# A change to a kernel

A Trainium2 kernel in raw Bass. Each change is traced through the code before it is run; then its result is given, and at the end why.

## The inputs

From the reference program:

~~~python
D_MODEL = 1024
BATCH = 1
SEQ = 256
DEPTH = 1
HEAD_DIM = 64
N_HEADS = D_MODEL // HEAD_DIM
MOBA_HEADS = N_HEADS // 2
DIL_HEADS = N_HEADS - MOBA_HEADS
MOBA_WIDTH = MOBA_HEADS * HEAD_DIM
DIL_WIDTH = DIL_HEADS * HEAD_DIM
MIX_WIDTH = MOBA_WIDTH + DIL_WIDTH
IN_WIDTH = 3 * MIX_WIDTH
MOBA_BLOCK = 256
MOBA_TOPK = 3
MOBA_Q_CHUNK = 32
DIL_PAIRS = ((128, 1), (512, 4), (2048, 16))
DIL_BLOCK = 128
REL_BUCKETS = 32
REL_MAX_EXACT = 16
REL_MAX_DIST = 2048
PEER_HEADS = 8
PEER_N_KEYS = 128
PEER_N_EXPERTS = PEER_N_KEYS * PEER_N_KEYS
PEER_TOPK = 16
PEER_DK = 128
PEER_CHUNK = 128
DEEPNORM_ALPHA = (2 * DEPTH) ** 0.25
DEEPNORM_BETA = (8 * DEPTH) ** -0.25
LN_EPS = 1e-5
NEG_INF = -1e30
kernel_name = "hybrid_moba_dilated_peer_block"
_drawn_inputs = setup_inputs
def setup_inputs(seed: int = 0) -> dict:
    key = jax.random.key(seed)
    ks = jax.random.split(key, 17)
    f32 = jnp.float32
    def nrm(k, shape, s):
        return jax.random.normal(k, shape, f32) * s
    beta = DEEPNORM_BETA
    col_scale = jnp.concatenate([
        jnp.ones((2 * MOBA_WIDTH,), f32), jnp.full((MOBA_WIDTH,), beta, f32),
        jnp.ones((2 * DIL_WIDTH,), f32), jnp.full((DIL_WIDTH,), beta, f32)])
    return {
        "x": nrm(ks[0], (BATCH, SEQ, D_MODEL), 1.0),
        "c": nrm(ks[1], (BATCH, D_MODEL), 1.0),
        "w_ada": nrm(ks[2], (DEPTH, D_MODEL, 6 * D_MODEL), 0.2 * D_MODEL ** -0.5),
        "b_ada": nrm(ks[3], (DEPTH, 6 * D_MODEL), 0.01),
        "w_in": nrm(ks[4], (DEPTH, D_MODEL, IN_WIDTH), D_MODEL ** -0.5) * col_scale,
        "rel_bias": nrm(ks[5], (N_HEADS, REL_BUCKETS), 0.2),
        "gn_moba": 1.0 + nrm(ks[6], (DEPTH, MOBA_WIDTH), 0.02),
        "gn_dil": 1.0 + nrm(ks[7], (DEPTH, DIL_WIDTH), 0.02),
        "w_out": nrm(ks[8], (DEPTH, MIX_WIDTH, D_MODEL), beta * MIX_WIDTH ** -0.5),
        "ln1_g": 1.0 + nrm(ks[9], (DEPTH, D_MODEL), 0.02),
        "ln1_b": nrm(ks[10], (DEPTH, D_MODEL), 0.02),
        "w_q_peer": nrm(ks[11], (DEPTH, D_MODEL, PEER_HEADS * PEER_DK), D_MODEL ** -0.5),
        "sub_keys": nrm(ks[12], (DEPTH, 2, PEER_N_KEYS, PEER_DK // 2), (PEER_DK // 2) ** -0.5),
        "peer_u": nrm(ks[13], (DEPTH, PEER_N_EXPERTS, D_MODEL), beta * D_MODEL ** -0.5),
        "peer_v": nrm(ks[14], (DEPTH, PEER_N_EXPERTS, D_MODEL), beta),
        "ln2_g": 1.0 + nrm(ks[15], (DEPTH, D_MODEL), 0.02),
        "ln2_b": nrm(ks[16], (DEPTH, D_MODEL), 0.02),
    }
def setup_inputs(seed=0):
    import zlib
    import numpy as np
    out = dict(_drawn_inputs(seed))
    spreads = {}
    factors = {'gn_moba': 11.416, 'gn_dil': 12.071, 'ln2_g': 8.351, 'ln2_b': 8.225}
    for name, (base, spread) in spreads.items():
        noise = np.random.default_rng([zlib.crc32(name.encode()), seed]).standard_normal(out[name].shape)
        drawn = base * np.exp(spread * noise) if base else spread * noise
        out[name] = __import__('jax').numpy.asarray(drawn.astype(out[name].dtype))
    for name, factor in factors.items():
        out[name] = (out[name] * factor).astype(out[name].dtype)
    return out
~~~

## The kernel

This version passes the check below. Parts that the changes do not touch are left out, as marked.

~~~python
import math
from contextlib import ExitStack
import numpy as np
import concourse.bass as bass
from concourse import mybir
F32 = mybir.dt.float32
I32 = mybir.dt.int32
U32 = mybir.dt.uint32
ALU = mybir.AluOpType
ACT = mybir.ActivationFunctionType
AX = mybir.AxisListType
P = 128
D = 1024
T = 256
NT = T // P
KC = D // P
HD = 64
NH = 16
CH = 512
BUCKETS = 32
ROW = 384
MASKED = -1e30
ALPHA = 2.0 ** 0.25
EPS = 1e-5
SCALE = HD ** -0.5
PH = 8
NK = 128
TOPK = 16
SLOTS = PH * TOPK
PAIR = 2 * TOPK
TURNS = SLOTS // PAIR
RING = 8
WRING = 4
TAKEN = -3e38
DIAGS = 4
PIECES = 12
EXP_PIECE = 7
STREAM = [("ada", 0), ("ada", 2), ("in", 0), ("ada", 1), ("ada", 3), ("in", 1), ("ada", 4), ("ada", 5), ("ada", 6), ("in", 2),
          ("in", 3), ("in", 4), ("ada", 7), ("ada", 8), ("in", 5), ("ada", 9), ("ada", 10), ("out", 1), ("out", 0), ("q", 0),
          ("ada", 11), ("q", 1)]
LN_PLACE, MOD_PLACE = 4, 5
W_PLACES = [0, 1, LN_PLACE, 2, 3, MOD_PLACE, 3, 1, 2, 0, 3, LN_PLACE, 1, 2, 1, 3, 2, LN_PLACE, 2, 3, 1]
W_ROUND = [W_PLACES[:n].count(place) for n, place in enumerate(W_PLACES)]
W_ORDER = [0, 2, 1, 3, 4, 5, 6, 7, 8, 9, 10, 11]
NARROW = [6, 7, 0, 1, 2, 3]
WIDE = [4, 5] + NARROW
WIDE_FROM = 36
G1, SH2, SC2, G2 = range(4)
UNITS = [(0, 0, 0, 0), (0, 0, 1, 0), (0, 1, 0, 0), (0, 1, 1, 0), (1, 1, 0, 0), (1, 1, 0, 1), (1, 1, 1, 0), (1, 1, 1, 1),
         (1, 0, 0, 0), (1, 0, 0, 1), (1, 0, 1, 0), (1, 0, 1, 1)]
FIRST = (0, 1)
PLAN = (
    [("wsum", 0), ("bias",), ("modp", 0), ("qkz", 0, 0), ("qkz", 0, 1), ("qkz", 1, 0), ("qkz", 1, 1), ("wsum", 2), ("modc", 0), ("qkh", 0, 0), ("qkh", 0, 1), ("wsum", 1), ("modp", 1),
     ("qkh", 1, 0), ("wsum", 3), ("modc", 1), ("qkh", 1, 1), ("qk", 0, 0), ("qk", 0, 1), ("qk", 1, 0), ("qk", 1, 1), ("wsum", 4)]
    + [("tflip", j) for j in range(8)]
    + [("wsum", 5), ("wsum", 6), ("S", 0), ("S", 1), ("v", 0, 0), ("Tr", 0), ("Tr", 1), ("wsum", 7), ("qk", 2, 0), ("PV", 0), ("PV", 1),
       ("modrow", 0), ("madd", 0), ("modrow", 1), ("madd", 1), ("qk", 2, 1), ("yT", 0, 0), ("modrow", 2), ("wsum", 8), ("madd", 2),
       ("qk", 3, 0), ("modrow", 3), ("madd", 3), ("qk", 3, 1), ("wsum", 9), ("S", 2), ("S", 3), ("modrow", 4), ("madd", 4),
       ("v", 1, 0), ("wsum", 10), ("Tr", 2), ("Tr", 3), ("modrow", 5), ("wo", 0, 0, 1), ("madd", 5), ("PV", 2), ("PV", 3), ("ny", 0),
       ("wo", 0, 0, 0), ("yT", 0, 1), ("xa", 0), ("modrow", 6), ("wo", 0, 1, 1), ("wo", 0, 1, 0), ("rows2",), ("madd", 6), ("ln1a", 0),
       ("v", 1, 1), ("ln1b", 0), ("hT", 0, 0), ("hT", 0, 1), ("S", 4), ("S", 5), ("q", 0, 0), ("Tr", 4),
       ("s", 0, 0, 0), ("s", 0, 0, 1), ("Tr", 5), ("q", 0, 1), ("s", 0, 1, 0), ("s", 0, 1, 1), ("PV", 4), ("PV", 5), ("v", 0, 1)]
)
PLAN = PLAN[:-3] + [("piece", 0, j) for j in range(PIECES)] + [("free", 1)] + PLAN[-3:] + [("free", 2), ("wsum", 11), ("modrow", 7), ("madd", 7), ("free", 3)]
HEAD1 = [(0,), (1, 2), (3,), (4, 5), (6,), (7,), (8,), (9, 10), (11,)]
BESIDE = {
    1: [("S", 6), ("S", 7)], 3: [("Tr", 6), ("Tr", 7)], 5: [("PV", 6), ("PV", 7)], 7: [("yT", 1, 1)],
    8: [("S", 8), ("S", 9)], 10: [("Tr", 8), ("Tr", 9)], 12: [("PV", 8), ("PV", 9)],
    15: [("S", 10), ("S", 11)], 17: [("Tr", 10), ("Tr", 11)], 19: [("PV", 10), ("PV", 11)], 20: [("ny", 1)], 21: [("yT", 1, 0)],
    22: [("wo", 1, 1, 1)], 24: [("wo", 1, 1, 0)], 25: [("xa", 1)], 26: [("wo", 1, 0, 1)], 28: [("wo", 1, 0, 0)], 29: [("free", 4), ("ln1a", 1)],
    31: [("ln1b", 1)], 32: [("q", 0, 2)], 34: [("s", 0, 2, 0)], 35: [("s", 0, 2, 1)], 37: [("hT", 1, 0)], 38: [("hT", 1, 1)],
    44: [("q", 0, 3)], 46: [("s", 0, 3, 0)], 47: [("s", 0, 3, 1)], 48: [("x1", 0)], 52: [("q", 1, 2)], 56: [("x1", 1)],
    60: [("q", 1, 3)], 68: [("q", 1, 0)], 76: [("q", 1, 1)],
} | {84 + 2 * i + z: [("s", 1, i, z)] for i in range(4) for z in range(2)}
def gather_steps(i):
    turn, s = divmod(i, TOPK)
    out = [("dot", i)]
    if i < len(HEAD1):
        out += [("piece", 1, j) for j in HEAD1[i]]
    head, j = divmod(i - TOPK // 2, TOPK)
    if head >= 0 and head + 2 < NT * PH and j < PIECES:
        out += [("piece", head + 2, j)]
    out += BESIDE.get(i, [])
    if i >= SLOTS:
        out += {SLOTS + 3: [("ln2a", 0)], SLOTS + 7: [("ln2b", 0)], SLOTS + 10: [("ln2c", 0, n) for n in range(2)]}.get(i, [])
    return out + [("slot", i)]
PLAN += [step for i in range(NT * SLOTS) for step in gather_steps(i)]
PLAN += [("ln2a", 1), ("ln2b", 1), ("ln2c", 1, 0), ("ln2c", 1, 1)]
CHUNK = {key: n for n, key in enumerate(STREAM)}
STEP_BANKS = 6
NO_FILL = ("qkz", "qkh", "modp", "ny", "xa", "rows2", "ln1a", "ln1b", "x1", "piece", "madd", "wsum", "free", "dot", "slot", "ln2a", "ln2b", "ln2c")
FILLS = [s for s in PLAN if s[0] not in NO_FILL]
LATE = [("wo", 0, 1, n) for n in range(2)]
PLACE = {s: (n % STEP_BANKS, n // STEP_BANKS) for n, s in enumerate(s for s in FILLS if s not in LATE)}
PLACE |= {s: (STEP_BANKS + n % 2, n // 2) for n, s in enumerate(LATE)}
RING_AT = [(NARROW[i % len(NARROW)] if i < WIDE_FROM else WIDE[(i - WIDE_FROM) % RING]) for i in range(NT * SLOTS)]
RING_ROUND = [RING_AT[:i].count(r) for i, r in enumerate(RING_AT)]
RING_BEFORE = [max((j for j in range(i) if RING_AT[j] == r), default=None) for i, r in enumerate(RING_AT)]
def unit_heads(u):
    t, g, par, half = UNITS[u]
    b0, n = (0, 4) if t == 0 else (2 * half, 2)
    return b0, n, 8 * g + 4 * par + b0
class Steps:
    def __init__(self, eng, sem):
        self.eng, self.sem, self.n = eng, sem, 0
    def then(self, ins):
        ins.then_inc(self.sem, 1)
        self.n = self.n + 1
    def settle(self):
        self.eng.wait_ge(self.sem, self.n)
def build(nc, A, out):
    ctx = ExitStack()
    with ctx:
        def sb(name, shape, dt=F32):
            return ctx.enter_context(nc.sbuf_tensor(name, shape, dt))
        def sem(name):
            return ctx.enter_context(nc.semaphore(name))
        ring = sb("ring", [P, RING, 2 * D])
        wring = ring[:].rearrange("p r c -> p (r c)").rearrange("p (w k n) -> p w k n", w=WRING, k=KC)
        xT_y = sb("xT_y", [P, KC * T])
        xT = xT_y[:].rearrange("p (k t) -> p k t", k=KC)
        y = xT_y[:].rearrange("p (t c) -> p t c", t=NT)
        hT_yT = sb("hT_yT", [P, KC * T])
        hT = hT_yT[:].rearrange("p (k t) -> p k t", k=KC)
        x = sb("x", [P, NT, D])
        QT_h2T = sb("QT_h2T", [P, KC * T])
        QT = QT_h2T[:].rearrange("p (b t) -> p b t", b=KC)
        h2T = [part.rearrange("p (k c) -> p k c", k=KC) for part in (xT_y[:, 0:D], QT_h2T[:, D:2 * D])]
        KT_qT = sb("KT_qT", [P, KC * T])
        KT = KT_qT[:].rearrange("p (b t) -> p b t", b=KC)
        qT = KT_qT[:].rearrange("p (t h c) -> p t h c", t=NT, h=PH)
        V_x1 = sb("V_x1", [P, NT, D])
        H_s = sb("H_s", [P, NH * T])
        hankel = H_s[:].rearrange("p (h k) -> p h k", h=NH)
        yT = [part.rearrange("p (k c) -> p k c", k=KC) for part in (H_s[:, D:2 * D], hT_yT[:, 0:D])]
        scores = H_s[:].rearrange("p (t h z n) -> p t h z n", t=NT, h=PH, z=2)
        T_h2 = sb("T_h2", [P, NH * T])
        toep = T_h2[:].rearrange("p (h k) -> p h k", h=NH)
# ... lines 139 to 143 left out
        places = [wring[:, n] for n in range(WRING)] + [tile[:].rearrange("p r (k n) -> p (r k) n", n=CH) for tile in (lnw, mod)]
        ln1 = H_s[:, NT * D:].rearrange("p (r c) -> p r c", r=2)
        halves = {"high": (T_h2[:, NT * D:], H_s[:, NT * D:])}
        acc = sb("acc", [P, 4, CH])
        probs = sb("probs", [P, 4 * CH])
# ... lines 149 to 162 left out
        badac = sb("badac", [P, 2 * KC])
        modc = sb("modc", [P, 2 * KC])
        gn = sb("gn", [P, KC])
        skT = sb("skT", [P, NK])
        epsc = sb("epsc", [P, 1])
# ... lines 168 to 193 left out
        bank = [ctx.enter_context(nc.psum_tensor(f"bank{i}", [P, CH], F32))[:] for i in range(8)]
# ... lines 195 to 197 left out
        c_in, badac_in, bias_in, xT_in, consts_in, x_in, rows_in, ln1_in, gnsk_in = (sem(n) for n in (
            "c_in", "badac_in", "bias_in", "xT_in", "consts_in", "x_in", "rows_in", "ln1_in", "gnsk_in"))
# ... lines 200 to 211 left out
        slot_in = [sem(f"slot_in{i}") for i in range(RING)]
        ring_free, slot_done = sem("ring_free"), sem("slot_done")
        dots_ready, diag_ready = sem("dots_ready"), sem("diag_ready")
        f_taken, out_ready, out_done = sem("f_taken"), sem("out_ready"), sem("out_done")
        def tile_sum(t):
            return (bank[STEP_BANKS:], bank[:2])[t]
        def filled(eng, step):
            b, n = PLACE[step]
            eng.wait_ge(bank_full[b], n + 1)
            return bank[b]
        def freed(step):
            return bank_free[PLACE[step][0]]
        def settle_bank(eng, step):
            b, n = PLACE[step]
            eng.wait_ge(bank_free[b], n + 1)
        def arrived(eng, n, z):
            eng.wait_ge(w_in[W_PLACES[n]][z], 16 * (W_ROUND[n] + 1))
        def chunk(eng, key):
            n = CHUNK[key]
            arrived(eng, n, 0)
            arrived(eng, n, 1)
            return places[W_PLACES[n]]
        def query_weights(eng, t, i):
            if t == 0 and i < 2:
                return lambda k, w=chunk(eng, ("q", 0)): w[:, k, :]
            part = "low" if i < 2 else "high"
            eng.wait_ge(wq_in[part], 32)
            w = [half.rearrange("p (k n) -> p k n", n=CH) for half in halves[part]]
            return lambda k: w[k // (KC // 2)][:, k % (KC // 2), :]
        def query_T(t, i):
            return qT_first[i] if t == 0 and i < 2 else qT[:, t, 2 * i:2 * i + 2]
        def summed(eng, c):
            eng.wait_ge(acc_ready, W_ORDER.index(c) + 1)
        block = ctx.enter_context(nc.Block())
        @block.sync
        def _(sp):
            sp.dma_start(cin[:], A["c"]).then_inc(c_in, 16)
            def load(key, halves=(0, 1)):
                n = CHUNK[key]
                src = A["w"][n].rearrange("p (k n) -> p k n", k=KC)
                for z in halves:
                    half = slice(KC // 2 * z, KC // 2 * (z + 1))
                    sp.dma_start(places[W_PLACES[n]][:, half], src[:, half]).then_inc(w_in[W_PLACES[n]][z], 16)
            load(("ada", 0))
            load(("ada", 2))
            sp.dma_start(xT, A["xT"].rearrange("p (k t) -> p k t", k=KC)).then_inc(xT_in, 16)
            load(("in", 0), (0,))
            load(("ada", 1))
            load(("ada", 3))
            load(("in", 1), (0,))
            load(("in", 0), (1,))
            load(("in", 1), (1,))
            summed(sp, 2)
            summed(sp, 3)
            load(("ada", 4))
            load(("ada", 5))
            load(("ada", 6))
            load(("in", 2))
            summed(sp, 4)
            load(("in", 3))
            filled(sp, ("qk", 0, 1))
            load(("in", 4))
            summed(sp, 5)
            load(("ada", 7))
            filled(sp, ("qk", 1, 1))
            sp.dma_start(mod[:].rearrange("p r c -> p (r c)"), A["b_ada_r"].broadcast_to([P, 4 * D])).then_inc(rows_in, 16)
            summed(sp, 6)
            load(("ada", 8))
            summed(sp, 7)
            load(("in", 5))
            sp.dma_start(x[:], A["x"].rearrange("(t p) c -> p t c", p=P)).then_inc(x_in, 16)
            sp.dma_start(gn[:], A["gn"]).then_inc(gnsk_in, 16)
            sp.dma_start(skT[:], A["skT"]).then_inc(gnsk_in, 16)
            filled(sp, ("qk", 2, 1))
            load(("ada", 9))
            filled(sp, ("tflip", 7))
            sp.dma_start(ln1.rearrange("p r c -> p (r c)"), A["ln"][:, 0:2 * D].broadcast_to([P, 2 * D])).then_inc(ln1_in, 16)
            summed(sp, 8)
            load(("ada", 10))
            filled(sp, ("qk", 3, 1))
            load(("out", 1))
            summed(sp, 10)
            load(("out", 0))
            load(("q", 0))
            filled(sp, ("v", 1, 1))
            load(("ada", 11))
            def load_half(part, z):
                n = CHUNK[("q", 1 if part == "high" else 0)]
                sp.dma_start(halves[part][z], A["w"][n, :, 2 * D * z:2 * D * z + 2 * D]).then_inc(wq_in[part], 16)
            sp.wait_ge(rows2_ready, 1)
            load_half("high", 1)
            settle_bank(sp, ("S", 7))
            load_half("high", 0)
            filled(sp, ("PV", len(UNITS) - 1))
            load_half("low", 0)
            for g in range(2):
                filled(sp, ("wo", 1, g, 1))
            sp.dma_start(lnw[:].rearrange("p r c -> p (r c)"), A["ln"].broadcast_to([P, 4 * D])).then_inc(lnw_in, 16)
            filled(sp, ("yT", 1, 0))
            filled(sp, ("yT", 1, 1))
            sp.wait_ge(sq_ready, 2)
            filled(sp, ("q", 0, 3))
            load_half("low", 1)
            for t in range(NT):
                for n in range(2):
                    half = slice(CH * n, CH * n + CH)
                    sp.wait_ge(out_ready, 2 * t + n + 1)
                    sp.dma_start(out[0, P * t:P * t + P, half], V_x1[:, t, half]).then_inc(out_done, 16)
            sp.wait_ge(out_done, 16 * 2 * NT)
        @block.tensor
        def _(pe):
            def open_bank(step):
                b, n = PLACE[step]
                if n:
                    pe.wait_ge(bank_free[b], n)
                return bank[b], bank_full[b]
            def product(dst, lhs, rhs, n=KC):
                for k in range(n):
                    last = nc.tensor.matmul(dst, lhs(k), rhs(k), start=(k == 0), stop=(k == n - 1))
                return last
            def slot(i):
                t, s = divmod(i, SLOTS)
                pe.wait_ge(diag_ready, i + 1)
                for n in range(2):
                    last = nc.tensor.matmul(tile_sum(t)[n], diag[:, i % DIAGS, :],
                                            ring[:, RING_AT[i], D + CH * n:D + CH * n + CH],
                                            start=(s == 0), stop=(s == SLOTS - 1))
                last.then_inc(slot_done, 1)
            def column_sums(dst, c):
                summed(pe, c)
                for j in range(4):
                    last = nc.tensor.matmul(dst[:, 4 * c + j:4 * c + j + 1], acc[:, c, P * j:P * j + P], ones[:, 0:1], start=True, stop=True)
                return last
            def projection(dst, c, i, parts):
                n = CHUNK[("in", (0, 1, 3, 4)[c])]
                w = places[W_PLACES[n]]
                for j in range(2):
                    for k in range(KC // 2 * parts[0], KC // 2 * (parts[-1] + 1)):
                        if i == 0 and j == 0 and k % (KC // 2) == 0:
                            arrived(pe, n, 2 * k // KC)
                        if c == 0 and i == 0 and j == 0:
                            pe.wait_ge(hT_ready, k + 1)
                        last = nc.tensor.matmul(dst[:, T * j:T * j + T], w[:, k, P * (2 * i + j):P * (2 * i + j) + P],
                                                hT[:, k, :], start=(k == 0 and c >= 2), stop=(k == KC - 1 and (j == 1 or c >= 2)))
                return last
            for step in PLAN:
                kind = step[0]
                if kind == "slot":
                    i = step[1]
                    if i == 0:
                        for late in LATE:
                            settle_bank(pe, late)
                    if i == SLOTS:
                        for b in range(2):
                            pe.wait_ge(bank_free[b], sum(1 for place in PLACE.values() if place[0] == b))
                    slot(i)
                if kind == "modp":
                    pe.wait_ge(set_ready, 1)
                    column_sums(open_bank(("modc", step[1]))[0], step[1])
                if kind == "qkz":
                    pe.wait_ge(set_ready, 1)
                    nc.tensor.matmul(open_bank(("qk",) + step[1:])[0], nought[:, 0:P], nought, start=True, stop=False)
                if kind == "qkh":
                    projection(bank[PLACE[("qk",) + step[1:]][0]], *step[1:], (0,))
                if kind in NO_FILL:
# ... lines 377 to 383 left out
                elif kind == "qk":
                    c, i = step[1:]
                    projection(dst, c, i, (1,) if c < 2 else (0, 1)).then_inc(full, 1)
                elif kind == "v":
                    g, t = step[1:]
                    w = chunk(pe, ("in", 2 + 3 * g))
                    product(dst[:], lambda k: hT[:, k, P * t:P * t + P], lambda k: w[:, k, :]).then_inc(full, 1)
                elif kind == "tflip":
                    pe.wait_ge(consts_in, 16)
# ... lines 393 to 398 left out
                elif kind == "S":
                    t, g, par, half = UNITS[step[1]]
                    b0, n, _ = unit_heads(step[1])
                    for i in range(2):
                        settle_bank(pe, ("qk", 2 * g, i))
                        settle_bank(pe, ("qk", 2 * g + 1, i))
                    r = slice(HD * par, HD * par + HD)
                    keys = P * (t + 1)
# ... lines 407 to 409 left out
                    last.then_inc(full, 1)
                elif kind == "Tr":
                    pe.wait_ge(exp_ready, step[1] + 1)
                    pe.wait_ge(consts_in, 16)
                    for j in range(4):
                        last = nc.tensor.transpose(dst[:, P * j:P * j + P], prob[:, step[1] % 2, P * j:P * j + P], ident)
                    last.then_inc(full, 1)
                elif kind == "PV":
                    t, g, par, half = UNITS[step[1]]
                    b0, n, _ = unit_heads(step[1])
                    settle_bank(pe, ("Tr", step[1]))
                    for tt in range(t + 1):
                        settle_bank(pe, ("v", g, tt))
# ... lines 423 to 428 left out
                    last.then_inc(full, 1)
                elif kind == "yT":
                    t, g = step[1:]
                    for u, unit in enumerate(UNITS):
                        if unit[:2] == (t, g):
                            settle_bank(pe, ("PV", u))
                    for j in range(4):
                        last = nc.tensor.transpose(dst[:, P * j:P * j + P], y[:, t, P * (4 * g + j):P * (4 * g + j) + P], ident)
                    last.then_inc(full, 1)
                elif kind == "wo":
                    t, g, n = step[1:]
                    w = chunk(pe, ("out", n))
                    settle_bank(pe, ("yT", t, g))
                    product(dst[:], lambda k: yT[t][:, KC // 2 * g + k, :], lambda k: w[:, KC // 2 * g + k, :], KC // 2).then_inc(full, 1)
                elif kind == "hT":
                    t, i = step[1:]
                    pe.wait_ge(h2_ready, t + 1)
                    for j in range(4):
                        last = nc.tensor.transpose(dst[:, P * j:P * j + P], h2[t][:, P * (4 * i + j):P * (4 * i + j) + P], ident)
                    last.then_inc(full, 1)
                elif kind == "q":
                    t, i = step[1:]
                    w = query_weights(pe, t, i)
                    settle_bank(pe, ("hT", t, 0))
                    settle_bank(pe, ("hT", t, 1))
                    for j in range(2):
                        c = P * (2 * (i % 2) + j)
                        last = product(dst[:, P * j:P * j + P], lambda k: w(k)[:, c:c + P], lambda k: h2T[t][:, k, :])
                    last.then_inc(full, 1)
                elif kind == "s":
                    t, i, z = step[1:]
                    pe.wait_ge(gnsk_in, 32)
                    settle_bank(pe, ("q", t, i))
                    r = slice(HD * z, HD * z + HD)
                    for j in range(2):
                        last = nc.tensor.matmul(dst[:, P * j:P * j + P], query_T(t, i)[r, j, :], skT[r, :], start=True, stop=True)
                    last.then_inc(full, 1)
        @block.scalar
        def _(act):
            own = Steps(act, act_step)
            nc.scalar.dma_start(badac[:], A["b_ada_c"]).then_inc(badac_in, 16)
            for name, dst in (("relT", relT[:]), ("onehot", onehot), ("maskrow", maskrow)):
                nc.scalar.dma_start(dst, A[name]).then_inc(bias_in, 16)
            nc.scalar.dma_start(consts[:], A["consts"]).then_inc(consts_in, 16)
            act.wait_ge(set_ready, 1)
            act.wait_ge(c_in, 16)
            nc.scalar.activation(ctanh[:], cin[:], ACT.Tanh, scale=0.5).then_inc(tanh_ready, 1)
            settle_bank(act, ("bias",))
            nc.scalar.dma_start(A["scratch"], biasrow).then_inc(biasrow_out, 16)
            act.wait_ge(biasrow_out, 16)
            shifts = bass.AP(A["scratch"].tensor, 0, [[1, P], [ROW, NH], [1, T]])
            nc.scalar.dma_start(hankel, shifts).then_inc(hankel_in, 16)
            def route_exp(head):
                act.wait_ge(best_ready, head + 1)
                nc.scalar.activation(bexp[:], bdiff[:], ACT.Exp, accum_out=bsum[:, 0:1]).then_inc(bexp_ready, 1)
            def weigh(i):
                r = i % PAIR
                act.wait_ge(dots_ready, i + 1)
                own.then(nc.scalar.activation(gel[:, r:r + 1], pre[:, r:r + 1], ACT.Gelu))
                if i % TOPK == 0:
                    act.wait_ge(g_ready, i // TOPK + 1)
                own.settle()
                own.then(nc.scalar.mul(weight[:, r:r + 1], gel[:, r:r + 1], g_all[:, i:i + 1]))
                own.settle()
                if i >= DIAGS:
                    act.wait_ge(slot_done, i - DIAGS + 1)
                nc.scalar.mul(diag[:, i % DIAGS, :], ident, weight[:, r:r + 1]).then_inc(diag_ready, 1)
            def load_sqrt():
                own.settle()
                own.then(nc.scalar.activation(spare[:], epsc[:], ACT.Sqrt))
            def evacuate(step, dst, src):
                nc.scalar.copy(dst, src).then_inc(freed(step), 1)
            def deviation(i, z):
                load_sqrt()
                act.wait_ge(mean_ready, i + 1)
                own.settle()
                own.then(nc.scalar.activation(junk[:], z, ACT.Square, bias=lnst[:, i, 2:3], accum_out=lnst[:, i, 3:4]))
                own.settle()
                nc.scalar.activation(lnst[:, i, 4:5], lnst[:, i, 3:4], ACT.Sqrt, bias=epsc[:], scale=1.0 / D).then_inc(std_ready, 1)
            for step in PLAN:
                kind = step[0]
                if kind == "tflip":
                    src = filled(act, step)
                    evacuate(step, T_h2[:, CH * step[1]:CH * step[1] + CH], src[:])
                elif kind == "qk":
                    c, i = step[1:]
                    dst = (QT, KT)[c % 2][:, 4 * (c // 2) + 2 * i:4 * (c // 2) + 2 * i + 2, :]
                    evacuate(step, dst, filled(act, step)[:].rearrange("p (j t) -> p j t", j=2))
                elif kind == "v":
                    g, t = step[1:]
                    evacuate(step, V_x1[:, t, CH * g:CH * g + CH], filled(act, step)[:])
                elif kind == "S":
                    t = UNITS[step[1]][0]
                    _, n, _ = unit_heads(step[1])
                    keys = P * (t + 1)
                    act.wait_ge(negmax_ready, step[1] + 1)
                    for j in range(n):
                        part = prob[:, step[1] % 2, keys * j:keys * j + keys]
                        last = nc.scalar.activation(part, part, ACT.Exp, bias=negmax[:, step[1], j:j + 1],
                                                    accum_out=psum_p[:, step[1], j:j + 1])
                    last.then_inc(exp_ready, 1)
                elif kind == "Tr":
                    if step[1] >= 2:
                        b, n = PLACE[("PV", step[1] - 2)]
                        act.wait_ge(bank_full[b], n + 1)
                    evacuate(step, probT[:, step[1] % 2, :], filled(act, step)[:])
                elif kind == "ny":
                    t = step[1]
                    load_sqrt()
                    for u, unit in enumerate(UNITS):
                        if unit[0] == t:
                            settle_bank(act, ("PV", u))
                    for g in range(2):
                        own.then(nc.scalar.activation(junk[:, 0:CH], y[:, t, CH * g:CH * g + CH], ACT.Square,
                                                      accum_out=ystat[:, t, 0, g:g + 1]))
                        own.settle()
                    nc.scalar.activation(ystat[:, t, 1, :], ystat[:, t, 0, :], ACT.Sqrt, bias=epsc[:],
                                         scale=1.0 / CH).then_inc(sq_ready, 1)
                elif kind == "ln1a":
                    t = step[1]
                    deviation(t, x[:, t, :])
                elif kind == "hT":
                    t, i = step[1:]
                    evacuate(step, h2T[t][:, 4 * i:4 * i + 4, :], filled(act, step)[:].rearrange("p (j c) -> p j c", j=4))
                elif kind == "q":
                    t, i = step[1:]
                    evacuate(step, query_T(t, i), filled(act, step)[:, 0:2 * P].rearrange("p (j c) -> p j c", j=2))
                elif kind == "s":
                    t, i, z = step[1:]
                    evacuate(step, scores[:, t, 2 * i:2 * i + 2, z, :], filled(act, step)[:, 0:2 * P].rearrange("p (j n) -> p j n", j=2))
                elif kind == "piece" and step[2] == EXP_PIECE:
                    route_exp(step[1])
                elif kind == "free":
                    if step[1] == 1:
                        filled(act, ("q", 0, 1))
                        act.sem_inc(ring_free, 2)
                    elif step[1] == 2:
                        filled(act, ("v", 0, 1))
                        act.sem_inc(ring_free, 2)
                    elif step[1] == 3:
                        summed(act, 11)
                        act.sem_inc(ring_free, 2)
                    else:
                        for g in range(2):
                            filled(act, ("wo", 1, g, 0))
                        act.sem_inc(ring_free, 2)
                elif kind == "dot":
                    weigh(step[1])
                elif kind == "ln2a":
                    deviation(NT + step[1], V_x1[:, step[1], :])
        @block.vector
        def _(dve):
            own = Steps(dve, dve_step)
            nc.vector.memset(ones[:], 1.0)
            nc.vector.memset(nought, 0.0)
            nc.vector.memset(epsc[:], EPS).then_inc(set_ready, 1)
            dve.wait_ge(tanh_ready, 1)
            own.then(nc.vector.tensor_scalar(ctanh[:], ctanh[:], 1.0, 0.5, ALU.add, ALU.mult))
            own.settle()
            nc.vector.tensor_tensor(cact[:], ctanh[:], cin[:], ALU.mult).then_inc(cact_ready, 1)
            def add_residual(i, gate, f, res, z):
                halves = [slice(CH * n, CH * n + CH) for n in range(2)]
                own.settle()
                for n in range(2):
                    src, ready, taken = f[n]
                    dve.wait_ge(*ready)
                    nc.vector.tensor_tensor(acc[:, n, :], src, gate[:, halves[n]], ALU.mult).then_inc(taken[0], 1)
                for n in range(2):
                    dve.wait_ge(*f[n][2])
                    own.then(nc.vector.scalar_tensor_tensor(z[:, halves[n]], res[:, halves[n]], ALPHA,
                                                            acc[:, n, :], ALU.mult, ALU.add, accum_out=lnst[:, i, n:n + 1]))
# ... lines 600 to 602 left out
            def gate(t, g):
                for n in range(2):
                    half = slice(CH * n, CH * n + CH)
                    src = filled(dve, ("wo", t, g, n))
                    nc.vector.scalar_tensor_tensor(acc[:, n, :], src, ystat[:, t, 2, g:g + 1], mod[:, G1, half],
                                                   ALU.mult, ALU.mult).then_inc(freed(("wo", t, g, n)), 1)
            def centre(i, z, gain, dst):
                dve.wait_ge(mean_ready, i + 1)
                own.then(nc.vector.scalar_tensor_tensor(dst, z, lnst[:, i, 2:3], gain, ALU.add, ALU.mult))
            def inverse(i):
                dve.wait_ge(std_ready, i + 1)
                nc.vector.reciprocal(lnst[:, i, 5:6], lnst[:, i, 4:5]).then_inc(inverse_ready, 1)
            def scale(i, centred, offset, dst):
                own.settle()
                dve.wait_ge(inverse_ready, i + 1)
                return nc.vector.scalar_tensor_tensor(dst, centred, lnst[:, i, 5:6], offset, ALU.mult, ALU.add)
            def dot(i):
                r = RING_AT[i]
                dve.wait_ge(slot_in[r], 16 * (RING_ROUND[i] + 1))
                nc.vector.tensor_tensor_reduce(ring[:, r, 0:D], ring[:, r, 0:D], h2[i // SLOTS], 1.0, 0.0,
                                               ALU.mult, ALU.add, pre[:, i % PAIR:i % PAIR + 1]).then_inc(dots_ready, 1)
            def route(head, piece):
                t, h = divmod(head, PH)
                both = scores[:, t, h]
# ... lines 627 to 629 left out
                own.settle()
                if piece == 0:
                    dve.wait_ge(consts_in, 16)
                    for z in range(2):
                        settle_bank(dve, ("s", t, h // 2, z))
                    for z in range(2):
                        own.then(nc.vector.max(v16[:, z, 0:8], both[:, z, :]))
                elif piece == 1:
                    for z in range(2):
                        own.then(nc.vector.match_replace(swork[:, z, :], v16[:, z, 0:8], both[:, z, :], TAKEN))
                    own.then(nc.vector.max_index(i16[:, 0, 0:8], v16[:, 0, 0:8], both[:, 0, :]))
                elif piece == 2:
                    for z in range(2):
                        own.then(nc.vector.max(v16[:, z, 8:16], swork[:, z, :]))
                    own.then(nc.vector.max_index(i16[:, 1, 0:8], v16[:, 1, 0:8], both[:, 1, :]))
                elif piece == 3:
                    own.then(nc.vector.tensor_tensor(cand[:, 0, :].rearrange("p (i j) -> p i j", i=TOPK),
                                                     v16[:, 0, :].unsqueeze(2).broadcast_to(square),
# ... lines 648 to 677 left out
            for step in PLAN:
# ... lines 679 to 714 left out
                elif kind == "madd":
# ... lines 716 to 719 left out
                    one = 0.0 if m // 2 == SH2 else 1.0
                    nc.vector.scalar_tensor_tensor(part, src[:], one, part, ALU.add, ALU.add).then_inc(freed(("modrow", m)), 1)
                elif kind == "S":
                    u = step[1]
# ... lines 724 to 750 left out
                elif kind == "xa":
                    t = step[1]
                    dve.wait_ge(x_in, 16)
                    dve.wait_ge(sq_ready, t + 1)
                    own.then(nc.vector.reciprocal(ystat[:, t, 2, :], ystat[:, t, 1, :]))
# ... lines 756 to 768 left out
                elif kind == "yT":
                    t, g = step[1:]
                    dve.wait_ge(gnsk_in, 32)
                    src = filled(dve, step)
                    nc.vector.tensor_tensor(yT[t][:, 4 * g:4 * g + 4, :], src[:].rearrange("p (j c) -> p j c", j=4),
# ... lines 774 to 812 left out
                elif kind == "ln2c":
                    t, n = step[1:]
                    half = slice(CH * n, CH * n + CH)
                    scale(NT + t, h2[t][:, half], lnw[:, 3, half], V_x1[:, t, half]).then_inc(out_ready, 1)
        @block.gpsimd
        def _(pool):
            for i in range(NT * SLOTS):
                r = RING_AT[i]
                if i % TOPK == 0:
                    pool.wait_ge(e_ready, i // TOPK + 1)
                if RING_BEFORE[i] is None:
                    pool.wait_ge(ring_free, 1 + sum(before is None for before in RING_BEFORE[:i]))
                else:
                    pool.wait_ge(slot_done, RING_BEFORE[i] + 1)
                nc.gpsimd.indirect_dma_start(ring[:, r, :], None, A["experts"],
                                             bass.IndirectOffsetOnAxis(ap=e_all[:, i:i + 1], axis=0)).then_inc(slot_in[r], 16)
def shape_constants():
    dist = (T - 1) - np.arange(ROW)
    n = np.maximum(dist, 1).astype(np.float32)
    large = BUCKETS // 2 + (np.log(n / 16) / math.log(2048 / 16) * 16).astype(np.int32)
    bucket = np.where(dist < 16, np.maximum(dist, 0), np.minimum(large, BUCKETS - 1))
    onehot = ((np.arange(BUCKETS)[:, None] == bucket) & (dist >= 0)).astype(np.float32)
    times = sum(((dist % d == 0) & (dist >= 0) & (dist <= w)).astype(np.int32) for w, d in ((128, 1), (512, 4), (2048, 16)))
    moba = np.where(dist >= 0, 0.0, MASKED)
    dil = np.where(times > 0, np.log(np.maximum(times, 1)), MASKED)
    maskrow = np.concatenate([np.tile(moba, (NH // 2, 1)), np.tile(dil, (NH // 2, 1))]).astype(np.float32)
    consts = np.concatenate([np.eye(P), np.eye(P)[::-1], np.tile(np.arange(TOPK), (P, 1))], 1).astype(np.float32)
    return onehot, maskrow, consts
def kernel(**inputs):
# ... lines 842 to 844 left out
    def columns(v):
        return v.reshape(-1, P).T
    def chunks(w):
        return w.reshape(KC, P, -1, CH).transpose(2, 1, 0, 3).reshape(-1, P, KC * CH)
# ... lines 849 to 866 left out
    feeds, A = {}, {}
    for name, v in arrays.items():
        v = np.ascontiguousarray(v)
        feeds[f"in_{name}"] = v
        A[name] = nc.dram_tensor(f"in_{name}", v.shape, mybir.dt.from_np(v.dtype), kind="ExternalInput").ap()
    A["scratch"] = nc.dram_tensor("scratch", (NH, ROW), F32, kind="Internal").ap()
    out = nc.dram_tensor("out_x", (1, T, D), F32, kind="ExternalOutput").ap()
# ... lines 874 to 877 left out
~~~

## The check

Each version is built for the chip and then run in the instruction-level simulator with its race detector on. The run must end, and the outputs must be finite and agree with the reference within bounds. A version can fail by a data race, a semaphore race, a deadlock, NaN or inf, wrong values, a read of memory that it has not written, or a refusal by the build. The simulator fills memory that was never written with NaN and refuses most reads of bytes that still belong to an earlier tile.

## Change 1, to the kernel above

~~~diff
--- before.py
+++ after.py
@@ -36,13 +36,13 @@
 PIECES = 12
 EXP_PIECE = 7
 STREAM = [("ada", 0), ("ada", 2), ("in", 0), ("ada", 1), ("ada", 3), ("in", 1), ("ada", 4), ("ada", 5), ("ada", 6), ("in", 2),
-          ("in", 3), ("in", 4), ("ada", 7), ("ada", 8), ("in", 5), ("ada", 9), ("ada", 10), ("out", 1), ("out", 0), ("q", 0),
-          ("ada", 11), ("q", 1)]
+          ("in", 3), ("in", 4), ("ada", 7), ("ada", 8), ("in", 5), ("ada", 9), ("ada", 10), ("out", 1), ("out", 0), ("ada", 11),
+          ("q", 0), ("q", 1)]
 LN_PLACE, MOD_PLACE = 4, 5
-W_PLACES = [0, 1, LN_PLACE, 2, 3, MOD_PLACE, 3, 1, 2, 0, 3, LN_PLACE, 1, 2, 1, 3, 2, LN_PLACE, 2, 3, 1]
+W_PLACES = [0, 1, LN_PLACE, 2, 3, MOD_PLACE, 3, 1, 2, 0, 3, LN_PLACE, 1, 2, 1, 3, 2, LN_PLACE, 2, 3, 3]
 W_ROUND = [W_PLACES[:n].count(place) for n, place in enumerate(W_PLACES)]
 W_ORDER = [0, 2, 1, 3, 4, 5, 6, 7, 8, 9, 10, 11]
-NARROW = [6, 7, 0, 1, 2, 3]
+NARROW = [2, 3, 6, 7, 0, 1]
 WIDE = [4, 5] + NARROW
 WIDE_FROM = 36
 G1, SH2, SC2, G2 = range(4)
@@ -50,22 +50,25 @@
          (1, 0, 0, 0), (1, 0, 0, 1), (1, 0, 1, 0), (1, 0, 1, 1)]
 FIRST = (0, 1)
 PLAN = (
-    [("wsum", 0), ("bias",), ("modp", 0), ("qkz", 0, 0), ("qkz", 0, 1), ("qkz", 1, 0), ("qkz", 1, 1), ("wsum", 2), ("modc", 0), ("qkh", 0, 0), ("qkh", 0, 1), ("wsum", 1), ("modp", 1),
-     ("qkh", 1, 0), ("wsum", 3), ("modc", 1), ("qkh", 1, 1), ("qk", 0, 0), ("qk", 0, 1), ("qk", 1, 0), ("qk", 1, 1), ("wsum", 4)]
+    [("qkz", 0, 0), ("qkz", 0, 1), ("qkz", 1, 0), ("wsum", 0), ("bias",), ("qkz", 1, 1), ("modp", 0), ("wsum", 2), ("modc", 0), ("qkh", 0, 0), ("qkh", 0, 1), ("wsum", 1), ("modp", 1),
+       ("qkh", 1, 0), ("wsum", 3), ("modc", 1), ("qkh", 1, 1), ("qk", 0, 0), ("qk", 0, 1), ("qk", 1, 0), ("qk", 1, 1), ("wsum", 4)]
     + [("tflip", j) for j in range(8)]
     + [("wsum", 5), ("wsum", 6), ("S", 0), ("S", 1), ("v", 0, 0), ("Tr", 0), ("Tr", 1), ("wsum", 7), ("qk", 2, 0), ("PV", 0), ("PV", 1),
-       ("modrow", 0), ("madd", 0), ("modrow", 1), ("madd", 1), ("qk", 2, 1), ("yT", 0, 0), ("modrow", 2), ("wsum", 8), ("madd", 2),
-       ("qk", 3, 0), ("modrow", 3), ("madd", 3), ("qk", 3, 1), ("wsum", 9), ("S", 2), ("S", 3), ("modrow", 4), ("madd", 4),
-       ("v", 1, 0), ("wsum", 10), ("Tr", 2), ("Tr", 3), ("modrow", 5), ("wo", 0, 0, 1), ("madd", 5), ("PV", 2), ("PV", 3), ("ny", 0),
-       ("wo", 0, 0, 0), ("yT", 0, 1), ("xa", 0), ("modrow", 6), ("wo", 0, 1, 1), ("wo", 0, 1, 0), ("rows2",), ("madd", 6), ("ln1a", 0),
-       ("v", 1, 1), ("ln1b", 0), ("hT", 0, 0), ("hT", 0, 1), ("S", 4), ("S", 5), ("q", 0, 0), ("Tr", 4),
-       ("s", 0, 0, 0), ("s", 0, 0, 1), ("Tr", 5), ("q", 0, 1), ("s", 0, 1, 0), ("s", 0, 1, 1), ("PV", 4), ("PV", 5), ("v", 0, 1)]
+       ("modrow", 0), ("madd", 0), ("modrow", 1), ("madd", 1), ("qk", 2, 1), ("yT", 0, 0), ("modrow", 2), ("madd", 2), ("wsum", 8),
+       ("qk", 3, 0), ("modrow", 3), ("madd", 3), ("qk", 3, 1), ("wsum", 9), ("modrow", 4), ("madd", 4), ("wsum", 10), ("S", 2), ("S", 3),
+       ("v", 1, 0), ("modrow", 5), ("madd", 5), ("Tr", 2), ("Tr", 3), ("wsum", 11), ("wo", 0, 0, 1), ("PV", 2), ("PV", 3), ("ny", 0),
+       ("wo", 0, 0, 0), ("yT", 0, 1), ("modrow", 6), ("xa", 0), ("wo", 0, 1, 1), ("wo", 0, 1, 0), ("rows2",), ("madd", 6), ("ln1a", 0),
+       ("v", 1, 1), ("free", 0), ("modrow", 7), ("ln1b", 0), ("hT", 0, 0), ("hT", 0, 1), ("madd", 7), ("q", 0, 0),
+       ("s", 0, 0, 0), ("s", 0, 0, 1), ("q", 0, 1), ("s", 0, 1, 0), ("s", 0, 1, 1)]
+    + [("piece", 0, j) for j in range(PIECES)]
+    + [("free", 1), ("S", 4), ("S", 5), ("v", 0, 1), ("free", 2)]
 )
-PLAN = PLAN[:-3] + [("piece", 0, j) for j in range(PIECES)] + [("free", 1)] + PLAN[-3:] + [("free", 2), ("wsum", 11), ("modrow", 7), ("madd", 7), ("free", 3)]
 HEAD1 = [(0,), (1, 2), (3,), (4, 5), (6,), (7,), (8,), (9, 10), (11,)]
+LAG = 2
 BESIDE = {
-    1: [("S", 6), ("S", 7)], 3: [("Tr", 6), ("Tr", 7)], 5: [("PV", 6), ("PV", 7)], 7: [("yT", 1, 1)],
-    8: [("S", 8), ("S", 9)], 10: [("Tr", 8), ("Tr", 9)], 12: [("PV", 8), ("PV", 9)],
+    0: [("Tr", 4)], 1: [("Tr", 5)], 2: [("PV", 4), ("PV", 5)],
+    3: [("S", 6), ("S", 7)], 5: [("Tr", 6), ("Tr", 7)], 7: [("PV", 6), ("PV", 7)], 9: [("S", 8), ("S", 9), ("yT", 1, 1)],
+    11: [("Tr", 8), ("Tr", 9)], 13: [("PV", 8), ("PV", 9)],
     15: [("S", 10), ("S", 11)], 17: [("Tr", 10), ("Tr", 11)], 19: [("PV", 10), ("PV", 11)], 20: [("ny", 1)], 21: [("yT", 1, 0)],
     22: [("wo", 1, 1, 1)], 24: [("wo", 1, 1, 0)], 25: [("xa", 1)], 26: [("wo", 1, 0, 1)], 28: [("wo", 1, 0, 0)], 29: [("free", 4), ("ln1a", 1)],
     31: [("ln1b", 1)], 32: [("q", 0, 2)], 34: [("s", 0, 2, 0)], 35: [("s", 0, 2, 1)], 37: [("hT", 1, 0)], 38: [("hT", 1, 1)],
@@ -83,8 +86,9 @@
     out += BESIDE.get(i, [])
     if i >= SLOTS:
         out += {SLOTS + 3: [("ln2a", 0)], SLOTS + 7: [("ln2b", 0)], SLOTS + 10: [("ln2c", 0, n) for n in range(2)]}.get(i, [])
-    return out + [("slot", i)]
+    return out + ([("slot", i - LAG)] if i >= LAG else [])
 PLAN += [step for i in range(NT * SLOTS) for step in gather_steps(i)]
+PLAN += [("slot", NT * SLOTS - LAG + i) for i in range(LAG)]
 PLAN += [("ln2a", 1), ("ln2b", 1), ("ln2c", 1, 0), ("ln2c", 1, 1)]
 CHUNK = {key: n for n, key in enumerate(STREAM)}
 STEP_BANKS = 6
@@ -279,9 +283,6 @@
             load(("ada", 8))
             summed(sp, 7)
             load(("in", 5))
-            sp.dma_start(x[:], A["x"].rearrange("(t p) c -> p t c", p=P)).then_inc(x_in, 16)
-            sp.dma_start(gn[:], A["gn"]).then_inc(gnsk_in, 16)
-            sp.dma_start(skT[:], A["skT"]).then_inc(gnsk_in, 16)
             filled(sp, ("qk", 2, 1))
             load(("ada", 9))
             filled(sp, ("tflip", 7))
@@ -292,9 +293,11 @@
             load(("out", 1))
             summed(sp, 10)
             load(("out", 0))
+            sp.dma_start(x[:], A["x"].rearrange("(t p) c -> p t c", p=P)).then_inc(x_in, 16)
+            summed(sp, 9)
+            load(("ada", 11))
+            summed(sp, 11)
             load(("q", 0))
-            filled(sp, ("v", 1, 1))
-            load(("ada", 11))
             def load_half(part, z):
                 n = CHUNK[("q", 1 if part == "high" else 0)]
                 sp.dma_start(halves[part][z], A["w"][n, :, 2 * D * z:2 * D * z + 2 * D]).then_inc(wq_in[part], 16)
@@ -470,6 +473,8 @@
             for name, dst in (("relT", relT[:]), ("onehot", onehot), ("maskrow", maskrow)):
                 nc.scalar.dma_start(dst, A[name]).then_inc(bias_in, 16)
             nc.scalar.dma_start(consts[:], A["consts"]).then_inc(consts_in, 16)
+            nc.scalar.dma_start(gn[:], A["gn"]).then_inc(gnsk_in, 16)
+            nc.scalar.dma_start(skT[:], A["skT"]).then_inc(gnsk_in, 16)
             act.wait_ge(set_ready, 1)
             act.wait_ge(c_in, 16)
             nc.scalar.activation(ctanh[:], cin[:], ACT.Tanh, scale=0.5).then_inc(tanh_ready, 1)
@@ -559,14 +564,14 @@
                 elif kind == "piece" and step[2] == EXP_PIECE:
                     route_exp(step[1])
                 elif kind == "free":
-                    if step[1] == 1:
+                    if step[1] == 0:
+                        filled(act, ("v", 1, 1))
+                        act.sem_inc(ring_free, 2)
+                    elif step[1] == 1:
                         filled(act, ("q", 0, 1))
                         act.sem_inc(ring_free, 2)
                     elif step[1] == 2:
                         filled(act, ("v", 0, 1))
-                        act.sem_inc(ring_free, 2)
-                    elif step[1] == 3:
-                        summed(act, 11)
                         act.sem_inc(ring_free, 2)
                     else:
                         for g in range(2):
~~~

### Trace

1. Hunks in order.
- `STREAM`: ada 11 becomes chunk 19 and q 0 chunk 20. `W_PLACES[20]` goes 1 -> 3. `NARROW` is rotated to start at ring slots 2, 3.
- `PLAN`: three `qkz` go ahead of `bias`; wsum 8, 10 and 11, modrow 7 and madd 7 move; the head 0 pieces precede S 4; `("free", 0)` is new and `("free", 3)` is gone. `BESIDE` respaces Tr/PV 4 to 9, S 6 to 9 and yT 1 1.
- `LAG = 2`: PE issues slot i-2 in step i, plus two at the tail.
- SP: the x load is later, ada 11 and q 0 are reordered, and `filled(sp, ("v", 1, 1))` goes. gn and skT move to the ACT queue.
- ACT `free`: 0 waits on v 1 1; the `summed(act, 11)` branch goes.

2. Weight places. Place w covers ring slots 2w and 2w+1 (4096 of 2048-column slots). Place 3 is used by chunks 4, 6, 10, 15, 19, 20. `W_ROUND[19]` = 4, so ada 11 waits for 80; `W_ROUND[20]` = 5, so q 0 waits for 96. Does ada 11 overwrite live data? Chunk 15 is ada 9, and `summed(sp, 9)` precedes `load(("ada", 11))`. Does q 0 overwrite ada 11? `summed(sp, 11)` precedes `load(("q", 0))`. Both loads therefore start after the previous wait on that semaphore was met. The removed wait on v 1 1 protected in 5 in place 1, which no later SP load now touches. `load_half` uses `CHUNK[...]`, so it follows the new indices. The host's packing of w is left out (part of `kernel`).

3. Ring hand-over. First gathers go to ring 2, 3, 6, 7, 0, 1 with thresholds 1 to 6, then at i = 36 and 37 to ring 4, 5 with thresholds 7 and 8.
- free 0 gives 2: ring 2, 3 is place 1, last held by in 5 (chunk 14), whose readers are v 1 0 and v 1 1. The line is `filled(act, ("v", 1, 1))`.
- free 1 gives 4: ring 6, 7 is place 3, q 0, read by q 0 0 and q 0 1. `filled(act, ("q", 0, 1))` covers both, as TensorE matmuls complete in program order (the Trainium skill, "TensorE: Matmul & The Clock Gate").
- free 2 gives 6: ring 0, 1 is place 0, in 2, last read by v 0 1.
- free 4 gives 8: place 2 holds out 0, and both `("wo", 1, g, 0)` are awaited.
The total is 8 and each pair matches. DVE's read of ada 11 in place 3 reaches ACT through SP, the q 0 load and PE.

4. Opening banks. Fills: bias (0,0), modc 0 (1,0), modc 1 (2,0), qk 0 0 (3,0), qk 0 1 (4,0), qk 1 0 (5,0), qk 1 1 (0,1). Could the early `qkz` wait for a bank that bias has not yet filled? The three moved ahead of bias are on round 0 of banks 3, 4, 5, with no free wait. `("qkz", 1, 1)` needs `bank_free[0]` >= 1 and stays behind `("bias",)`. `pe.wait_ge(set_ready, 1)` covers `nought`, which DVE memsets before that increment. Closed.

5. Later banks: does a fill wait for a drain that lies behind it? The gate reads `ystat[:, t, 2, g:g + 1]`, written in `xa`, so wo 0 0 n cannot drain before xa 0. With k = wo 0 0 1: PV 2 is k+1, PV 3 k+2, wo 0 0 0 k+3, yT 0 1 k+4, modrow 6 k+5, v 1 1 k+6. v 1 1 is the first to need k's bank, and xa 0 stands before it. The wo 0 1 pair is on banks 6 and 7. If xa 0 also needs that pair, PE must pass modrow 6 first, which needs k-1 = Tr 3; ACT drains it after PV 1. No cycle.
modrow 7 is k+7 and needs PV 2. hT 0 0 needs PV 3, hT 0 1 needs wo 0 0 0, q 0 0 needs yT 0 1, s 0 0 0 needs modrow 6, and madd 6 precedes it. q 0 1 is k+13 and needs modrow 7 drained; madd 7 stands ahead of q 0 0. S 4, S 5, v 0 1, Tr 4 are k+16 to k+19 and wait on ACT evacuations already planned.

6. Column sums in `acc`. The wsum and modrow lines are left out; four slots and `c` suggest slot c % 4. Chunk 11 would use slot 3 and be live from wsum 11 to modrow 7. Is it overwritten? `gate` and `add_residual` write `acc[:, n, :]` with n in 0 and 1 only. Slot 3's older owner, chunk 7, is read by modrow 3, and madd 3 comes before wsum 11. Slot 1 (chunk 9) is read by modrow 5, now with madd 5 ahead of wo 0 0 1; slot 0 (chunk 8) by modrow 4, ahead too. Slot 2 (chunk 10) is not touched by the gates. The order 8, 9, 10, 11 still matches `W_ORDER`. Whether an unseen view such as `junk` or `qT_first` shares slot 3 cannot be read; for q 0 0, PE order puts modrow 7 first anyway. No printed line contradicts the move.

7. Does SP feed wsum 11 without a cycle? SP waits qk 3 1, summed 10, summed 9, all planned before wsum 11; then it issues ada 11. `summed(sp, 11)` needs only DVE, and rows2 is later in the plan. x is its own tile, and its reader has `dve.wait_ge(x_in, 16)`. gn and skT are own tiles; two increments of 16 meet the waits for 32 in DVE yT and PE s. A shared sum of 32 needs both complete, so the queue's completion order does not matter.

8. Attention respacing. prob and probT alternate by u % 2. S 4, S 5 are before step 0; Tr 4 step 0, Tr 5 step 1, PV 4/5 step 2; S 6/7 step 3, Tr 6/7 step 5, PV 6/7 step 7; S 8/9 and yT 1 1 step 9; Tr 8/9 step 11; PV 8/9 step 13; S 10/11 step 15. S u always follows Tr u-2, and Tr u follows PV u-2, which ACT awaits by `bank_full[b]`. DVE's own wait for prob is left out, but its producer precedes it. yT 1 1 settles PV 4 to 7, present by step 7. Its destination `hT_yT[:, 0:D]` overlays hT, last read by v 0 1; PE issues that before yT 1 1, and DVE waits for yT's fill. Closed.
Pieces ahead of S 4: their scores s 0 0 z come first, and `settle_bank(dve, ("s", t, h // 2, z))` holds. s 0 0 and s 0 1 write H_s columns below 1024, while yT[0] sits at 1024 to 2047 and ln1 above.

9. LAG. Step 0 and 1 issue no slot; step 2 issues slot 0, step 130 slot 128, step 255 slot 253, the tail 254 and 255: all 256 once, in order. ACT at dot i waits `slot_done` >= i-3, so slot i-4, issued in step i-2. The diag ring of 4 does not lock. For i = 4: slot 0, step 2. DVE dot 6 needs gather 6 into ring 2, needing slot 0: step 2. Dot 38 (ring 2, previous 30) needs slot 30: step 32. Always earlier in the plan.
For `i == 0`, the LATE banks are settled before slot 0. For `i == SLOTS`, in step 130, all bank 0 and 1 fills are past (last at step 91). ln2a 0 in step 131 needs slot 127, issued in step 129. ln2a 1 stands after the tail slots.
Could dot i overwrite `pre[:, i % PAIR]` before ACT read it? Gather i waits on a slot at most 8 back, whose diag follows Gelu of i-32 on ACT. Closed.

10. Weighing. No printed line yields a cycle, an early overwrite or a wrong index. The riskiest new access is gathers 0 and 1 into ring slots 2 and 3 over in 5, closed by `filled(act, ("v", 1, 1))` before the first `act.sem_inc(ring_free, 2)`. The next is q 0 over ada 11 in place 3, closed by `summed(sp, 11)`. The remaining doubt is a hidden alias of `acc` slot 3. The forecast is a pass.

Verdict before the run: it passes the check (chance of passing: 86 in 100).

### Result

The version passed the check. It also gave the right result on a Trainium2 chip.

## Why change 1 passed

A near version deadlocked:

~~~text
DeadlockException: Deadlock detected!
simulate(): machine quiescent with 14 timeline(s) still parked — deadlock:
  Core 0: PE waits for ACT, ACT waits for DVE, DVE waits for PE.
  Core 0: PE is stuck at I-147 (Matmult, kernel.py:377): bank_free0 (Sem108) is 0 and must be >= 1. ACT I-1851 (TensorCopy, kernel.py:506) would add 1, but comes 5 instructions after I-1841, where ACT is stuck; 17 more instructions would add to it.
  Core 0: ACT is stuck at I-1841 (DMACopy, kernel.py:483): bank_free0 (Sem108) is 0 and must be >= 1. DVE I-3946 (TensorTensor, kernel.py:689) would add 1, but DVE is stuck at it; 17 more instructions would add to it.
[cut]
~~~

From that version to this one:

~~~diff
--- before.py
+++ after.py
@@ -51,6 +51,5 @@
 FIRST = (0, 1)
 PLAN = (
-    [("qkz", c, i) for c in range(2) for i in range(2)]
-    + [("wsum", 0), ("bias",), ("modp", 0), ("wsum", 2), ("modc", 0), ("qkh", 0, 0), ("qkh", 0, 1), ("wsum", 1), ("modp", 1),
+    [("qkz", 0, 0), ("qkz", 0, 1), ("qkz", 1, 0), ("wsum", 0), ("bias",), ("qkz", 1, 1), ("modp", 0), ("wsum", 2), ("modc", 0), ("qkh", 0, 0), ("qkh", 0, 1), ("wsum", 1), ("modp", 1),
        ("qkh", 1, 0), ("wsum", 3), ("modc", 1), ("qkh", 1, 1), ("qk", 0, 0), ("qk", 0, 1), ("qk", 1, 0), ("qk", 1, 1), ("wsum", 4)]
     + [("tflip", j) for j in range(8)]
~~~

The place that could most easily break is the first reuse of bank 0. The fills run bias (0,0), modc 0 (1,0), modc 1 (2,0), qk 0 0 (3,0), qk 0 1 (4,0), qk 1 0 (5,0), qk 1 1 (0,1). So only `("qkz", 1, 1)` meets `if n: pe.wait_ge(bank_free[b], n)` with n = 1. The passing version puts it behind `("bias",)`; the other three need no free bank.

The near version issued all four `qkz` first. PE then waited at Matmult I-147 for bank_free0 >= 1 before it had issued the bias fill. ACT stood at DMACopy I-1841, which matches `settle_bank(act, ("bias",))` ahead of the scratch DMA. DVE stood at TensorTensor I-3946, which would add the 1; it is likely the bias drain, waiting for the fill that PE had not issued. The message gives the cycle PE, ACT, DVE, PE.

The deciding rule comes from the code: PE walks `PLAN` in order, so a fill that reuses a bank must stand after the fill whose drain it awaits.

The trace in hindsight. The forecast was right, and step 4 decided it: it asked the near version's exact question and closed it with the right bank and count.
Step 9, "all bank 0 and 1 fills are past (last at step 91)": the last such fill is s 1 3 0, index 103, bank 1, at step 90; step 91 fills bank 2. The conclusion stands.
Step 9, "Gather i waits on a slot at most 8 back": gathers 0 to 5, 36 and 37 wait on no slot. Gather 36 follows gather 35, which waits for slot 29, so `pre` stays safe.
Step 6 rested on left-out wsum and modrow lines and guessed slot c % 4; steps 5 and 8 leaned on unseen DVE waits. The pass shows no fault there in the simulator; the chip result was also right.

To carry over. When bank-opening matmuls are hoisted in a plan that one engine issues in order, number the fills per bank and check that each opening with round above 0 stands after the previous fill of that bank.
